# A change to a kernel

A Trainium2 kernel in raw Bass. Each change is traced through the code before it is run; then its result is given, and at the end why.

## The inputs

From the reference program:

~~~python
D_MODEL = 1024
BATCH = 1
SEQ = 512
DEPTH = 2
PLE_DIM = 256
HEAD_DIM = 64
SB_WIDTH = D_MODEL // 4
SB_HEADS = SB_WIDTH // HEAD_DIM
MLA_WIDTH = D_MODEL // 2
MLA_HEADS = MLA_WIDTH // HEAD_DIM
MLA_NOPE_DIM = 64
MLA_ROPE_DIM = 32
MLA_V_DIM = HEAD_DIM
MLA_Q_RANK = 384
MLA_KV_RANK = 256
CONV_WIDTH = D_MODEL // 4
CONV_K = 3
MIX_WIDTH = SB_WIDTH + MLA_WIDTH + CONV_WIDTH
IN_SIZES = (SB_WIDTH, SB_WIDTH, SB_WIDTH,
            MLA_Q_RANK, MLA_KV_RANK, MLA_ROPE_DIM,
            CONV_WIDTH, CONV_WIDTH, CONV_WIDTH)
IN_WIDTH = sum(IN_SIZES)
D_FF = 2816
Q_BLOCK = 128
ROPE_BASE = 10000.0
EPS = 1e-6
NEG_INF = -1e30
DEPTH_2 = 1
POOL_WINDOWS = (2, 4, 8, 16)
POOL_GROUPS = len(POOL_WINDOWS)
POOL_WIDTH = D_MODEL // 2
POOL_GROUP_DIM = POOL_WIDTH // POOL_GROUPS
RNN_WIDTH = D_MODEL
RNN_HEADS = 16
RNN_HEAD_DIM = RNN_WIDTH // RNN_HEADS
RNN_CONV = 4
LRU_C = 8.0
D_FF_2 = 3 * D_MODEL
FFN_CONV = 3
N_BRANCH = 2
RMS_EPS = 1e-6
IN_POOL = POOL_WIDTH
def setup_inputs(seed=0):
    out = dict(first_inputs(seed))
    for name, value in second_inputs(seed + 1).items():
        if name != "x":
            out[name + "_2"] = value
    return out
def setup_inputs(seed=0):
    import zlib
    import numpy as np
    out = dict(_drawn_inputs(seed))
    spreads = {}
    factors = {'g_mla_q': 7.43,
     'g_mla_kv': 4.621,
     'g_ffn2_post': 2.736,
     'g_ple_pre': 3.691,
     'g_mix_post_2': 2.882,
     'pool_scale_2': 3.359,
     'b_rg_gates_2': 50.554,
     'g_ffn_post_2': 3.14,
     'ffn_conv_b_2': 8.0,
     'g_ple_gate_2': 8.0,
     'g_ple_post_2': 6.029,
     'conv_b_2': 3.296}
    for name, (base, spread) in spreads.items():
        noise = np.random.default_rng([zlib.crc32(name.encode()), seed]).standard_normal(out[name].shape)
        drawn = base * np.exp(spread * noise) if base else spread * noise
        out[name] = __import__('jax').numpy.asarray(drawn.astype(out[name].dtype))
    for name, factor in factors.items():
        out[name] = (out[name] * factor).astype(out[name].dtype)
    return out
~~~

## The kernel

This version passes the check below. Parts that the changes do not touch are left out, as marked.

~~~python
from contextlib import ExitStack
import numpy as np
import concourse.bass as bass
from concourse import mybir
F32 = mybir.dt.float32
F32R = mybir.dt.float32r
BF16 = mybir.dt.bfloat16
I32 = mybir.dt.int32
ACT = mybir.ActivationFunctionType
ALU = mybir.AluOpType
AXX = mybir.AxisListType.X
P = 128
T = 512
# ... lines 14 to 16 left out
LAYERS = 2
FF = 2816
FF2 = 3072
# ... lines 20 to 23 left out
UNIT = 1024
# ... lines 25 to 27 left out
ROPE = 32
QK = HD + ROPE
# ... lines 30 to 32 left out
POOL_WINDOWS = (2, 4, 8, 16)
NEG_INF = -1e30
ROPE_BASE = 10000.0
# ... lines 36 to 43 stand in the diff
QUARTERS = {"b11": (0, 0), "sum": (0, 0), "b22": (1, 1), "b21": (1, 0), "third": (0, 1)}
ADDED = {"sum": (0, 1), "third": (1, 1)}
SPLIT_OF = ("b11", "sum", "sum", "b21", "third", "b22", "sum")
# ... lines 47 to 50 left out
    def done(self, *events):
        self.count += self.step
        for event in events:
            assert self.table.get(event, self.count) == self.count, event
            self.table[event] = self.count
        return self.handle, self.step
    def at(self, *event):
        return self.handle, self.table[event] if self.counted else 1
# ... lines 59 to 66 left out
def param_rows():
# ... lines 68 to 70 left out
    second = [[("g_mix_pre_2", 8), ("g_mix_post_2", 8), ("pool_scale_2", 4), ("conv_w_2", 32),
               ("conv_b_2", 8), ("b_rg_gates_2", 16), ("lru_lambda_2", 8), ("g_ffn_pre_2", 8)],
              [("g_ffn_post_2", 8), ("ffn_conv_w_2", 72), ("ffn_conv_b_2", 24), ("g_ple_gate_2", 8),
               ("g_ple_post_2", 8)]]
    return layer, second
# ... lines 76 to 82 stand in the diff
        for s, kind in enumerate(STAGES):
            if kind == "ffn":
# ... lines 85 to 94 left out
    def rows(self, name, layer, first, k, col, width):
        source = self.a[name][layer, first:first + k * P, col:col + width]
        return source.rearrange("(k p) n -> p k n", p=P), (k, width)
    def heads(self, name, layer, first, width, lo, hi):
# ... lines 99 to 110 stand in the diff
            for kp in range(4):
                self.add((s, "gu", g, kp), self.rows(gate, l, kp * 256, 2, g * 256, 256),
# ... lines 113 to 117 left out
        for no, (col, width) in enumerate(((512, 512), (1024, 512), (1440, 512), (1952, 256), (0, 512))):
# ... lines 119 to 149 left out
    def first(self, s):
# ... lines 151 to 158 left out
    def tiles(self):
        own = {u: NSPLIT + i for s in range(len(STAGES)) for i, u in enumerate(self.held(s))}
        own.update({u: 2 * NSPLIT + i for s in (4, 8) for i, u in enumerate(self.first(s)[:2])})
        tile, before, last, ring = [], [], {}, 0
        for u in range(len(self.units)):
            t = own.get(u, ring % NSPLIT)
            ring += u not in own
            tile.append(t)
            before.append(last.get(t))
# ... lines 168 to 174 stand in the diff
        def load(key, parts, slot, stage=None):
            order.append((key, parts, slot, held_by.get(slot), stage))
            slot_of[key], held_by[slot] = slot, key
        for u, parts in enumerate(self.units):
            name = names[u]
            s = name[0]
# ... lines 181 to 187 stand in the diff
                for q in QUARTERS:
# ... lines 189 to 202 left out
def build_program(nc, a, out):
    with ExitStack() as ctx:
# ... lines 205 to 212 left out
        def at(name, shape, dt, offset):
            return nc.alloc_sbuf_tensor_at(name, shape, dt, offset=int(offset))
        def sb(name, shape, dt=F32):
            size = 4
            for n in shape[1:]:
                size *= n
            return at(name, shape, dt, take(size))
# ... lines 220 to 227 left out
        R = sb("R", [P, T])
        RP = sb("RP", [P, T])
        g_at = cursor[0]
        G = [sb(f"G{i}", [P, T]) for i in range(2)]
        U = [sb(f"U{i}", [P, T]) for i in range(2)]
        posi = at("posi", [P, T], I32, g_at)
        ang, turns = U
        rope_at = take(4 * KB)
# ... lines 236 to 238 left out
        par = sb("par", [P, 2 * 75 + 92 + 120])
        first_gains = sb("first_gains", [P, DC])
        eps = sb("eps", [P, 1])
        tiny = sb("tiny", [P, 1])
# ... lines 243 to 253 stand in the diff
        ntri = consts[:, 3 * P:4 * P]
# ... lines 255 to 260 left out
        cosT = at("cosT", [P, T], F32, rope_at)
# ... lines 262 to 272 stand in the diff
        SL = hid_tile("SL", [P, 4, 4, HALF], 64, F32R)
# ... lines 274 to 299 left out
        PTOK = hid_tile("PTOK", [P, 2, T], 44)
# ... lines 301 to 328 left out
        PH = hid_tile("PH", [P, TC, T], 88, F32R)
# ... lines 330 to 336 stand in the diff
        high = sem("s_weights_high")
        low = sem("s_weights_low")
        pe = sem("s_tensor")
        act = sem("s_scalar")
        vec = sem("s_vector")
        pool = sem("s_gpsimd")
        added = {q: sem(f"s_weights_added_{q}", 16) for q in ADDED}
# ... lines 344 to 353 left out
        stored = sem("s_stored", 16)
# ... lines 355 to 361 stand in the diff
        first_row = 0
# ... lines 363 to 366 left out
        for part in second_rows:
# ... lines 368 to 385 left out
        def col2(name, n):
            return par[:, cs[name] + n:cs[name] + n + 1]
        def groups(s):
# ... lines 389 to 394 stand in the diff
            return tile[:].rearrange("p (c t) -> p c t", c=2)
# ... lines 396 to 406 left out
        def raw_of(u):
            if u in product_of:
                s, g, ph = product_of[u]
# ... lines 410 to 422 left out
        def third(bank):
            return ps[bank][:].rearrange("p (u c) -> p u c", u=2)
# ... lines 425 to 434 left out
        def split_high(e, u):
            n = W.size(u)
            if u not in product_of:
                e.wait_ge(*landed[raw_of(u)].at(u))
            else:
                s, g, ph = product_of[u]
                if ph in (1, 4):
                    e.wait_ge(*added[SPLIT_OF[ph]].at(s, g))
                elif ph in (2, 6):
                    e.wait_ge(*vec.at("weight_sum", s, g, ph))
                else:
                    e.wait_ge(*quarter_landed(s, g, SPLIT_OF[ph]))
            tiles_free(e, u)
            e.activation(WH[tile_of[u]][:, 0:n], raw[raw_of(u)][:, 0:n], ACT.Copy).then_inc(*high.done((u,)))
        def split_low(e, u):
            n = W.size(u)
            e.wait_ge(*high.at(u))
            e.tensor_tensor(WL[tile_of[u]][:, 0:n], raw[raw_of(u)][:, 0:n], WH[tile_of[u]][:, 0:n].bitcast(F32),
                            ALU.subtract).then_inc(*low.done((u,)))
# ... lines 454 to 458 left out
        MIX_AHEAD = {s: [W[s, "in", no, kp] for no in range(1, 5) for kp in range(4)] +
# ... lines 460 to 463 left out
        STEPS = MLA_HEADS // 2 * TC
# ... lines 465 to 476 left out
        def sync_program(e):
            for key, parts, slot, earlier, stage in loads:
# ... lines 479 to 484 left out
                for source, shape in parts:
# ... lines 486 to 488 left out
                    k, width = shape
# ... lines 490 to 606 left out
        def tensor_group(e, s, name, units, cols, banks, free, after={}, early=None):
# ... lines 608 to 681 left out
        def group_banks(g):
            return range(4) if g % 2 == 0 else range(4, DC)
# ... lines 684 to 691 left out
        def tensor_first_rows(e, units, operand, ready, free, banks=range(DC)):
# ... lines 693 to 721 left out
        def tensor_last_rows(e, s, units, operand, ready, free, banks=range(DC)):
# ... lines 723 to 725 left out
            for h in range(2):
                order = ([(k, b) for k in held for b in range(4)] + [(k, b) for b in range(4, DC) for k in held]
                         if h == 0 else [(k, b) for b in range(DC) for k in held])
                for k, b in order:
                    u = units[k]
                    if h == 0 and b == 0:
                        e.wait_ge(*low.at(u))
# ... lines 733 to 744 left out
                        tensor_first_squares(e, s)
# ... lines 746 to 752 stand in the diff
        def tensor_seven(e, s, g):
            x, y, z = group_banks(g)[:3]
            x_free, _, z_free, _ = group_free(s, g - 2)
# ... lines 756 to 766 left out
            for ph, (bank, opens, operand, waits) in enumerate(products):
                u = W[s, "seven", g, ph]
                e.wait_ge(*low.at(u))
# ... lines 770 to 776 left out
                last.then_inc(*pe.done(("seven", s, g, ph), ("unit", u)))
        def tensor_ffn(e, s):
            n_groups = groups(s)
            def cols(i, j):
                first = (i % 2) * 512 + j * 256 + (i // 2) * P
                return slice(first, first + P)
            tensor_first_group(e, s, "gate_up0", cols, rows_free(s - 1) if s else [[]] * 4)
            for g in range(1, n_groups):
                if g > 1:
# ... lines 786 to 801 stand in the diff
                             [*group_banks(n_groups), *group_banks(n_groups - 1)])
# ... lines 803 to 806 left out
        def tensor_embeddings(e, s, c, first_bank, free):
            u = W[s, "proj", c]
            e.wait_ge(*low.at(u))
            e.wait_ge(*vec.at("tokens_low", s))
            for i in range(4):
                b = first_bank + i
                for wait in free[i]:
# ... lines 814 to 828 left out
            tensor_group(e, s, "gate", [W[s, "gate", 0, kp] for kp in range(4)], wide, range(4),
                         [[act.at("embedding", s, b)] for b in range(4)], {(3, 1, 0): both_squares})
# ... lines 831 to 883 left out
        def tensor_mix(e, s):
# ... lines 885 to 888 left out
            def keys_rope():
                e.wait_ge(*vec.at("rope_weights", s, DC - 1))
                e.wait_ge(*act.at("x_scale", s))
                for kc in range(DC):
                    rows = slice(kc % 4 * ROPE, kc % 4 * ROPE + ROPE)
# ... lines 894 to 919 left out
            free = [[act.at("lat_exp", s, STEPS - 1, h)] for h in range(2)]
# ... lines 921 to 1178 left out
        def scalar_x_scale(e, s):
            e.wait_ge(*pe.at("x_squares", s))
            inverse_root(e, R[:], ps[7][:], D, "x_scale", s)
        def scalar_x_sum_high(e, s):
            e.wait_ge(*vec.at("x_sum", s))
            e.activation(two(XSH), TZ[:, :, part(0)], ACT.Copy).then_inc(*act.done(("x_sum_high", s)))
# ... lines 1185 to 1299 left out
        def scalar_first_high(e, u, c, *event):
            e.activation(WH[tile_of[u]][:, c], raw[raw_of(u)][:, c], ACT.Copy).then_inc(*high.done(event))
        def scalar_first_input(e, n, columns, *halves):
            e.activation(HH[:, n, columns], X[:, n, columns], ACT.Copy, scale=pre_gain(0, n)).then_inc(*act.done(
                *[("h_high", 0, h, n) for h in halves]))
        def scalar_masks(e):
            e.wait_ge(*consts_in.at("consts"))
            e.wait_ge(*pe.at("warm"))
            for i, c0 in enumerate((0, 5 * P, 6 * P)):
                e.activation(masks[:, i, :], consts[:, c0:c0 + P], ACT.Copy).then_inc(*act.done(("masks", i)))
            e.wait_ge(*act.at("masks", 2))
            e.activation(round_ones[:], ones, ACT.Copy).then_inc(*act.done(("round_ones",)))
        def scalar_tables(e):
            for name, table in (("sin", sinT), ("cos", cosT)):
# ... lines 1314 to 1320 stand in the diff
                e.activation(HF[:, (n + 4) % DC, :], X[:, n, :], ACT.Copy, scale=pre_gain(s, n)).then_inc(*act.done(
# ... lines 1322 to 1327 left out
        def scalar_sum_high(e, s, i):
            e.wait_ge(*vec.at("input_sum", s, i))
            if s == 0 and i == 0:
                e.wait_ge(*low.at(FIRST - 1))
            e.activation(SH[:, i, :, :], SF[:, i, :, :], ACT.Copy).then_inc(*act.done(("input_high", s, i)))
        def scalar_copy(e, s, g, name, ph, bank, target, *waits):
            e.wait_ge(*pe.at("seven", s, g, ph))
            for wait in waits:
                e.wait_ge(*wait)
            e.activation(target, third(bank), ACT.Copy).then_inc(*act.done((name, s, g)))
        def scalar_silu(e, s, g, j):
            e.wait_ge(*vec.at("evacuated", s, g, 2 * j))
# ... lines 1340 to 1358 stand in the diff
                scalar_full(e, s, *range(5))
            scalar_full(e, s, 5)
            split_high(e, ahead[1])
# ... lines 1362 to 1402 stand in the diff
                    scalar_hidden_high(e, s, 1)
# ... lines 1404 to 1453 stand in the diff
            e.wait_ge(*tokens_in.at("tokens", s))
            if s == LAST:
                e.wait_ge(*pe.at("unit", W[s - 1, "down", 15]))
            e.activation(token_high(s)[:], tokens[:], ACT.Copy).then_inc(*act.done(("tokens_high", s)))
        def scalar_sigmoid(e, s, n, columns, event):
            e.wait_ge(*vec.at("gated", *event[1:]))
            e.activation(Y[:, n, columns], Y[:, n, columns], ACT.Sigmoid).then_inc(*act.done(event))
        def scalar_ple(e, s):
# ... lines 1462 to 1467 left out
            def wide_square(n):
# ... lines 1469 to 1471 left out
                e.activation(SQ_WIDE[1 - n % 2][:] if n else U[0][:], Y[:, n, :], ACT.Square).then_inc(*act.done(
# ... lines 1473 to 1525 left out
        def scalar_mix(e, s):
            ahead = list(MIX_AHEAD[s])
# ... lines 1528 to 1556 left out
        def scalar_attention(e, s):
# ... lines 1558 to 1565 left out
            def q_nope(b):
                e.wait_ge(*pe.at("q_nope", s, b))
                for q in range(2):
                    e.activation(QM[0:HD, 2 * b + q, :], ps[b][q * HD:(q + 1) * HD, :], ACT.Copy,
                                 scale=QK ** -0.5).then_inc(*act.done(("q_nope", s, b) if q else ("q_nope", s, b, 0)))
# ... lines 1571 to 1774 left out
        def stt(e, o, in0, scalar, in1, op0, op1):
            return e.scalar_tensor_tensor(out=o, in0=in0, scalar=scalar, in1=in1, op0=op0, op1=op1)
# ... lines 1777 to 1815 left out
        def vector_tables(e):
            e.wait_ge(*pos_in.at("positions"))
            e.tensor_copy(ang[:], posi[:]).then_inc(*vec.done(("angle", 0)))
            e.wait_ge(*consts_in.at("consts"))
            e.wait_ge(*vec.at("angle", 0))
            e.tensor_scalar(ang[:], ang[:], inv, None, ALU.mult).then_inc(*vec.done(("angle",)))
            for name, t, quarter in (("sin", sinT, 0.0), ("cos", cosT, 0.25)):
                e.wait_ge(*(vec.at("angle") if name == "sin" else vec.at("sin")))
                e.tensor_scalar(turns[:], ang[:], 1.0 / TWO_PI, quarter, ALU.mult, ALU.add).then_inc(*vec.done((name, 0)))
                e.wait_ge(*vec.at(name, 0))
                e.tensor_scalar(turns[:], turns[:], MAGIC, MAGIC, ALU.add, ALU.subtract).then_inc(*vec.done((name, 1)))
                e.wait_ge(*vec.at(name, 1))
                stt(e, t[:], turns[:], -C1, ang[:], ALU.mult, ALU.add).then_inc(*vec.done((name, 2)))
                for i, c in enumerate((-C2, -C3)):
                    e.wait_ge(*vec.at(name, 2 + i))
                    stt(e, t[:], turns[:], c, t[:], ALU.mult, ALU.add).then_inc(*vec.done((name, 3 + i)))
                e.wait_ge(*vec.at(name, 4))
                e.tensor_scalar(t[:], t[:], quarter * TWO_PI, 3.1415925, ALU.add, ALU.min).then_inc(*vec.done((name, 5)))
                e.wait_ge(*vec.at(name, 5))
                e.tensor_scalar(t[:], t[:], -3.1415925, None, ALU.max).then_inc(*vec.done((name,)))
# ... lines 1836 to 1854 left out
        def vector_x_sum_low(e, s):
            e.wait_ge(*act.at("x_sum_high", s))
            e.tensor_tensor(two(XSL), TZ[:, :, part(0)], two(XSH).bitcast(F32), ALU.subtract).then_inc(*vec.done(
                ("x_sum_low", s)))
# ... lines 1859 to 1896 left out
        def vector_end(e, s):
# ... lines 1898 to 1940 left out
        def vector_tokens(e, s, tokens):
            e.wait_ge(*act.at("tokens_high", s))
            e.tensor_tensor(token_low(s)[:], tokens[:], token_high(s)[:].bitcast(F32), ALU.subtract).then_inc(*vec.done(
                ("tokens_low", s)))
        def scaled(e, o, bank, s, *event):
            return e.tensor_tensor(o, ps[bank][:], R[:], ALU.mult).then_inc(*vec.done(event))
# ... lines 1947 to 1966 left out
        def vector_sum_low(e, s, i):
            e.wait_ge(*act.at("input_high", s, i))
# ... lines 1969 to 1975 stand in the diff
            target = raw_quarter(s, g, "sum")
            e.tensor_tensor(target[:], target[:], raw_quarter(s, g, other)[:], ALU.add).then_inc(*vec.done(
                ("weight_sum", s, g, ph)))
        def vector_gate_scale(e, s, g, j):
            e.wait_ge(*pe.at(f"gate_up{g}", s, 2 * j))
            scaled(e, G[j][:], group_banks(g)[2 * j], s, "evacuated", s, g, 2 * j)
# ... lines 1982 to 1996 stand in the diff
                e.wait_ge(*act.at("c21", s, g))
                e.wait_ge(*vec.at("c22", s, g))
# ... lines 1999 to 2017 stand in the diff
            vector_sums(e, s, True)
            vector_variance(e, s)
            e.wait_ge(*act.at("x_scale", s))
# ... lines 2021 to 2026 stand in the diff
                vector_tokens(e, s + 1, PTOK)
# ... lines 2028 to 2031 left out
            for i in range(3):
                split_low(e, after_seven(s, 1, i))
                if i < 2:
# ... lines 2035 to 2052 stand in the diff
                split_low(e, after_seven(s, g, 0))
                if g == last:
# ... lines 2055 to 2058 left out
                    vector_hidden_low(e, s, 1)
                vector_weight_sum(e, s, g + 1, 2)
# ... lines 2061 to 2139 stand in the diff
                ("gated", *event)))
        def vector_gated(e, s, n, columns, gate, *events):
            e.wait_ge(*act.at("gate", *gate))
            e.tensor_tensor(Y[:, n, columns], Y[:, n, columns], E[:, n, columns], ALU.mult).then_inc(*vec.done(*events))
        def vector_ple(e, s):
# ... lines 2145 to 2155 left out
            e.wait_ge(*act.at("x_scale", s))
# ... lines 2157 to 2267 left out
        def vector_mix(e, s):
            ahead = list(MIX_AHEAD[s])
# ... lines 2270 to 2361 left out
            e.tensor_tensor(CV[:, 4 + j, :], CV[:, 4 + j, :], CV[:, j, :], ALU.mult).then_inc(*vec.done(("conv", s, j)))
# ... lines 2363 to 2512 left out
        def vector_mix2(e, s):
# ... lines 2514 to 2670 left out
            fetch(4)
# ... lines 2672 to 2684 stand in the diff
            for s, kind in enumerate(STAGES):
                if s in SEVEN:
# ... lines 2687 to 2707 left out
        def gpsimd_mix2(e, s):
            for g in range(4):
                width = POOL_WINDOWS[g]
# ... lines 2711 to 2734 left out
        def _(e):
            sync_program(e)
        @block.scalar
        def _(e):
            scalar_program(e)
        @block.vector
        def _(e):
            vector_program(e)
        @block.gpsimd
        def _(e):
            gpsimd_program(e)
        @block.tensor
        def _(e):
# ... lines 2748 to 2755 left out
def constant_table():
# ... lines 2757 to 2775 left out
    c[:, 8 * P + 17 + ROPE:] = c[:, 7 * P:8 * P].reshape(P, 4, ROPE).sum(1)
    return c
# ... lines 2778 to 2785 stand in the diff
    v["x"] = np.ascontiguousarray(x.reshape(P, DC, T).transpose(1, 0, 2))
    for name in ("p", "p_2"):
# ... lines 2788 to 2793 stand in the diff
    for name in [name for name, _ in layer] + [name for part in second for name, _ in part]:
# ... lines 2795 to 2810 left out
~~~

## The check

Each version is built for the chip and then run in the instruction-level simulator with its race detector on. The run must end, and the outputs must be finite and agree with the reference within bounds. A version can fail by a data race, a semaphore race, a deadlock, NaN or inf, wrong values, a read of memory that it has not written, or a refusal by the build. The simulator fills memory that was never written with NaN and refuses most reads of bytes that still belong to an earlier tile.

## Change 1, to the kernel above

~~~diff
--- before.py
+++ after.py
@@ -36,8 +36,7 @@
 CONSTS = 8 * P + 1 + 16 + 64
 KB = 1024
 HALF = T // 2
-SEVEN = (0, 2, 4, 6)
-SEVEN_GROUPS = range(2, 11)
+SEVEN = (0, 2, 4, 6, 9)
 PHASES = 7
 SUM_PRODUCTS = (1, 2, 4, 5)
 EXTRA = 4
@@ -76,7 +75,9 @@
 STAGES = ("ffn", "mix", "ffn", "ple") * LAYERS + ("mix2", "ffn", "ple")
 LAST = len(STAGES) - 1
 def layer_of(s):
-    return s // 4
+    return s // 4 if s < 8 else 0
+def seven_groups(s):
+    return range(2, (FF2 if s > 8 else FF) // 256)
 class Weights:
     def __init__(self, a):
         self.a, self.units, self.place = a, [], {}
@@ -99,12 +100,12 @@
         source = self.a[name][layer, first:first + P, :].rearrange("p (h c) -> p h c", c=width)
         return source[:, :, lo:hi], (MLA_HEADS, hi - lo)
     def ffn(self, s):
-        l = layer_of(s) if s < 8 else 0
+        l = layer_of(s)
         gate, up, down, width, shift = (
             ("w_up_2", "w_up_2", "w_down_2", FF2, FF2) if s > 8 else
             ("w1_gate", "w1_up", "w1_down", FF, 0) if s % 4 == 0 else ("w2_gate", "w2_up", "w2_down", FF, 0))
         for g in range(width // 256):
-            if s in SEVEN and g in SEVEN_GROUPS:
+            if g in seven_groups(s):
                 for ph in range(PHASES):
                     self.add((s, "seven", g, ph))
                 continue
@@ -168,7 +169,8 @@
             last[t] = u
         return tile, before
     def quarter(self, s, g, q):
-        return self.a["w1_quarters" if s % 4 == 0 else "w2_quarters"][layer_of(s), g, q[0], q[1]]
+        name = "up_quarters" if s > 8 else "w1_quarters" if s % 4 == 0 else "w2_quarters"
+        return self.a[name][layer_of(s), g, q[0], q[1]]
     def loads(self):
         names = {u: key for key, u in self.place.items()}
         order, slot_of, held_by, turn, queue = [], {}, {}, 0, []
@@ -181,7 +183,7 @@
             if name[1] == "seven":
                 if name[3]:
                     continue
-                first = name[2] == SEVEN_GROUPS[0]
+                first = name[2] == seven_groups(s)[0]
                 if first:
                     queue = [NRAW + FIRST + EXTRA - 1, turn, 1 - turn, *range(NRAW + FIRST, NRAW + FIRST + EXTRA - 1)]
                     untouched = set(queue[3:])
@@ -243,11 +245,10 @@
         first_means = sb("first_means", [P, 16])
         stats = sb("stats", [P, 12])
         masks = sb("masks", [P, 3, P], BF16)
-        fw_cols = sb("fw_cols", [P, 4, 2])
         spare_raw = sb("spare_raw", [P, UNIT])
         Q5C = sb("Q5C", [P, 2, HALF])
         VE = sb("VE", [P, T])
-        C = at("C", [P, 2, 2, 2, HALF], F32, g_at)
+        C = at("C", [P, 2, 2, T], F32, g_at)
         ident = consts[:, 0:P]
         ones = consts[:, P:2 * P]
         nones = consts[:, 2 * P:3 * P]
@@ -262,11 +263,9 @@
         sinT = at("sinT", [P, T], F32, rope_at + 2 * KB)
         def hid_tile(name, shape, kb, dt=F32):
             return at(name, shape, dt, hid_at + kb * KB)
-        HIDH = hid_tile("HIDH", [P, 24, T], 0, F32R)
-        HIDL = hid_tile("HIDL", [P, 24, T], 48, F32R)
-        HIDF = hid_tile("HIDF", [P, 22, T], 0)
-        HIDL_LOW = hid_tile("HIDL_LOW", [P, 22, T], 0, F32R)
-        HIDH_HIGH = hid_tile("HIDH_HIGH", [P, 22, T], 48, F32R)
+        HIDF = hid_tile("HIDF", [P, 24, T], 0)
+        HIDL_LOW = hid_tile("HIDL_LOW", [P, 24, T], 0, F32R)
+        HIDH_HIGH = hid_tile("HIDH_HIGH", [P, 24, T], 48, F32R)
         HF = hid_tile("HF", [P, DC, T], 8)
         SH = hid_tile("SH", [P, 4, 4, HALF], 48, F32R)
         SF = hid_tile("SF", [P, 4, 4, HALF], 64)
@@ -330,7 +329,7 @@
         gate_blocks = hid_tile("gate_blocks", [P, DC, P], 88)
         pw = at("pw", [P, TC, P], F32, rope_at)
         lam = at("lam", [P, 3, 8], F32, rope_at + 2 * KB)
-        CG = [at(f"CG{j}", [P, T], F32, rope_at + 2 * KB * j) for j in range(2)]
+        CG = at("CG", [P, 2, T], F32, rope_at)
         banks = ctx.enter_context(nc.psum_tensor("banks", [P, DC, T], F32))
         ps = [banks[:, i, :] for i in range(DC)]
         landed = [sem(f"s_weights_landed{i}", 16) for i in range(NRAW + FIRST + EXTRA)]
@@ -355,7 +354,7 @@
         W = Weights(a)
         tile_of, before_in_tile = W.tiles()
         loads, slot_of = W.loads()
-        product_of = {W[s, "seven", g, ph]: (s, g, ph) for s in SEVEN for g in SEVEN_GROUPS for ph in range(PHASES)}
+        product_of = {W[s, "seven", g, ph]: (s, g, ph) for s in SEVEN for g in seven_groups(s) for ph in range(PHASES)}
         first_units = [W.first(s) for s in range(len(STAGES))]
         layer_rows, second_rows = param_rows()
         cp, cs, widths = {}, {}, []
@@ -389,6 +388,8 @@
             return (FF2 if s > 8 else FF) // 256
         def part(h):
             return slice(h * HALF, (h + 1) * HALF)
+        def quadrant(t, j):
+            return C[:, :, j, part(t)]
         def pair(tile, m, h):
             return tile[:, 2 * m:2 * m + 2, part(h)]
         def two(tile):
@@ -746,7 +747,7 @@
         def wide(i, j):
             return slice(j * 512 + i * P, j * 512 + i * P + P)
         def group_free(s, g):
-            if s in SEVEN and g in SEVEN_GROUPS:
+            if g in seven_groups(s):
                 return [[act.at("c21", s, g)], [act.at("c11", s, g)], [vec.at("c12", s, g)],
                         [vec.at("evacuated", s, g % 2, 3)]]
             return [[vec.at("evacuated", s, g, i)] for i in range(4)]
@@ -786,16 +787,14 @@
                     free = group_free(s, g - 2)
                 else:
                     free = (second_free(s - 1) if s else [[], [], []]) + [[act.at("x_scale", s)]]
-                    if s in SEVEN:
-                        free[3].append(vec.at("variance", s))
-                if s in SEVEN and g in SEVEN_GROUPS:
+                    free[3].append(vec.at("variance", s))
+                if g in seven_groups(s):
                     tensor_seven(e, s, g)
                     continue
                 tensor_group(e, s, f"gate_up{g}", [W[s, "gu", g, kp] for kp in range(4)], cols, group_banks(g), free,
                              early=(lambda: tensor_x_squares(e, s)) if g == 1 else None)
             tensor_last_rows(e, s, [W[s, "down", k] for k in range(2 * n_groups)],
-                             lambda k: ((HIDH_HIGH if s in SEVEN else HIDH)[:, k, :],
-                                        (HIDL_LOW if s in SEVEN else HIDL)[:, k, :]),
+                             lambda k: (HIDH_HIGH[:, k, :], HIDL_LOW[:, k, :]),
                              lambda k: [vec.at("hidden_low", s, k)],
                              [group_free(s, n_groups - (1 if b in group_banks(n_groups - 1) else 2))[b % 4]
                               for b in range(DC)],
@@ -1314,7 +1313,7 @@
                 e.wait_ge(*vec.at(name))
                 e.activation(table[:], table[:], ACT.Sin).then_inc(*act.done((name,)))
         def after_seven(s, g, i):
-            return W[s, "seven", g + 1, i] if g < SEVEN_GROUPS[-1] else W[s, "down", i]
+            return W[s, "seven", g + 1, i] if g < seven_groups(s)[-1] else W[s, "down", i]
         def scalar_full(e, s, *chunks):
             for n in chunks:
                 e.wait_ge(*vec.at("x", s, 1, n // 2) if s else vec.at("h_low", 0, 1, n))
@@ -1340,19 +1339,43 @@
             e.activation(G[j][:], G[j][:], ACT.Silu).then_inc(*act.done(("gate", s, g, j)))
         def scalar_silu_half(e, s, g, t):
             e.wait_ge(*vec.at("gate_scaled", s, g, t))
-            e.activation(C[:, 0, t, :, :], C[:, 0, t, :, :], ACT.Silu).then_inc(*act.done(("gate_half", s, g, t)))
+            e.activation(C[:, 0, :, part(t)], C[:, 0, :, part(t)], ACT.Silu).then_inc(*act.done(("gate_half", s, g, t)))
+        def scalar_tap(e, s, g, j, columns, gate, *event):
+            e.activation(CG[:, j, columns], gate, ACT.Identity, bias=col2("ffn_conv_b_2", 2 * g + j),
+                         scale=col2("ffn_conv_w_2", 48 + 2 * g + j)).then_inc(*act.done(event))
+        def scalar_taps(e, s, g):
+            for j in range(2):
+                e.wait_ge(*vec.at("evacuated", s, g, 2 * j))
+                if g:
+                    e.wait_ge(*vec.at("hidden", s, 2 * g - 2 + j))
+                scalar_tap(e, s, g, j, slice(0, T), G[j][:], "tap", s, g, j)
+        def scalar_taps_half(e, s, g, t):
+            e.wait_ge(*vec.at("gate_scaled", s, g, t))
+            e.wait_ge(*(vec.at("hidden", s, 3) if g == seven_groups(s)[0] else vec.at("hidden_half", s, g - 1, t)))
+            for j in range(2):
+                scalar_tap(e, s, g, j, part(t), C[:, 0, j, part(t)], "tap_half", s, g, t, j)
+        def scalar_gelu(e, s, g, j):
+            e.wait_ge(*vec.at("gate_conv", s, g, j))
+            e.activation(CG[:, j, :], CG[:, j, :], ACT.Gelu_apprx_tanh).then_inc(*act.done(("gate", s, g, j)))
+        def scalar_gelu_half(e, s, g, t):
+            e.wait_ge(*vec.at("gate_conv_half", s, g, t))
+            e.activation(CG[:, :, part(t)], CG[:, :, part(t)], ACT.Gelu_apprx_tanh).then_inc(*act.done(
+                ("gate_half", s, g, t)))
+        def first_half_read(s, g):
+            return vec.at("gate_conv_half", s, g, 1) if s > 8 else vec.at("hidden_half", s, g, 0)
         def scalar_hidden_high(e, s, k):
             e.wait_ge(*vec.at("hidden", s, k))
             if k < 16:
-                e.wait_ge(*pe.at("seven", s, SEVEN_GROUPS[-1], SUM_PRODUCTS[k % 8 // 2]))
+                e.wait_ge(*pe.at("seven", s, seven_groups(s)[-1], SUM_PRODUCTS[k % 8 // 2]))
             else:
-                e.wait_ge(*low.at(W[s, "seven", SEVEN_GROUPS[-1], 6]))
+                e.wait_ge(*low.at(W[s, "seven", seven_groups(s)[-1], 6]))
             e.activation(HIDH_HIGH[:, k, :], HIDF[:, k, :], ACT.Copy).then_inc(*act.done(("hidden_high", s, k)))
         def scalar_c21(e, s, g):
-            scalar_copy(e, s, g, "c21", 6, group_banks(g)[0], C[:, :, 1, 0, :])
-        def scalar_seven(e, s):
+            scalar_copy(e, s, g, "c21", 6, group_banks(g)[0], quadrant(1, 0))
+        def scalar_ffn(e, s):
+            conv = s > 8
             ahead = [W[s, "gu", 1, kp] for kp in range(4)]
-            last = SEVEN_GROUPS[-1]
+            last = seven_groups(s)[-1]
             split_high(e, ahead[0])
             scalar_x_sum_high(e, s)
             if s == 0:
@@ -1362,41 +1385,57 @@
             scalar_full(e, s, 6, 7)
             scalar_x_scale(e, s)
             split_high(e, ahead[2])
+            if conv:
+                scalar_taps(e, s, 0)
             split_high(e, ahead[3])
             if s in (2, 6):
                 scalar_tokens(e, s + 1, PTOK)
-            scalar_silu(e, s, 0, 0)
-            scalar_silu(e, s, 0, 1)
+            for j in range(2):
+                if conv:
+                    scalar_gelu(e, s, 0, j)
+                else:
+                    scalar_silu(e, s, 0, j)
             scalar_sum_high(e, s, 0)
             scalar_sum_high(e, s, 1)
             for i in range(3):
                 split_high(e, after_seven(s, 1, i))
                 if i < 2:
                     scalar_sum_high(e, s, 2 + i)
-            for g in SEVEN_GROUPS:
+            for g in seven_groups(s):
                 x, y, z = group_banks(g)[:3]
-                first = g == SEVEN_GROUPS[0]
+                first = g == seven_groups(s)[0]
                 if not first:
                     scalar_c21(e, s, g - 1)
+                    if conv:
+                        scalar_gelu_half(e, s, g - 1, 0)
                 split_high(e, W[s, "seven", g, 3])
-                if first:
+                if conv and first:
+                    scalar_taps(e, s, 1)
+                elif conv:
+                    scalar_taps_half(e, s, g - 1, 1)
+                elif first:
                     scalar_silu(e, s, 1, 0)
                     scalar_silu(e, s, 1, 1)
                 else:
                     scalar_silu_half(e, s, g - 1, 1)
                 scalar_copy(e, s, g, "p1", 0, x, third(y), group_free(s, g - 2)[1][0])
                 split_high(e, W[s, "seven", g, 4])
+                if conv and first:
+                    scalar_gelu(e, s, 1, 0)
+                    scalar_gelu(e, s, 1, 1)
+                elif conv:
+                    scalar_gelu_half(e, s, g - 1, 1)
                 scalar_copy(e, s, g, "q5", 1, z, Q5C[:], *([] if first else [vec.at("c22", s, g - 1)]))
                 split_high(e, W[s, "seven", g, 5])
-                scalar_copy(e, s, g, "u2", 2, x, C[:, :, 0, 1, :],
-                            vec.at("hidden", s, 3) if first else vec.at("hidden_half", s, g - 1, 0))
+                scalar_copy(e, s, g, "u2", 2, x, quadrant(0, 1), *((vec.at("hidden", s, 3),) if first else (
+                    vec.at("hidden_half", s, g - 1, 0), first_half_read(s, g - 1))))
                 split_high(e, W[s, "seven", g, 6])
-                scalar_copy(e, s, g, "c11", 3, y, C[:, :, 0, 0, :],
-                            vec.at("hidden", s, 3) if first else vec.at("hidden_half", s, g - 1, 0))
+                scalar_copy(e, s, g, "c11", 3, y, quadrant(0, 0), *((vec.at("hidden", s, 3),) if first else (
+                    vec.at("hidden_half", s, g - 1, 0), first_half_read(s, g - 1))))
                 split_high(e, after_seven(s, g, 0))
                 if g == last:
                     scalar_hidden_high(e, s, 0)
-                scalar_copy(e, s, g, "u3", 4, x, C[:, :, 1, 1, :],
+                scalar_copy(e, s, g, "u3", 4, x, quadrant(1, 1),
                             vec.at("hidden", s, 3) if first else vec.at("hidden_half", s, g - 1, 1))
                 split_high(e, after_seven(s, g, 1))
                 if g == last:
@@ -1404,50 +1443,25 @@
                 split_high(e, after_seven(s, g, 2))
                 if g == last:
                     scalar_hidden_high(e, s, 2)
-                scalar_silu_half(e, s, g, 0)
+                if conv:
+                    scalar_taps_half(e, s, g, 0)
+                else:
+                    scalar_silu_half(e, s, g, 0)
             scalar_c21(e, s, last)
-            scalar_silu_half(e, s, last, 1)
-            for k in range(3, FF // P):
+            if conv:
+                scalar_gelu_half(e, s, last, 0)
+                scalar_taps_half(e, s, last, 1)
+                scalar_gelu_half(e, s, last, 1)
+            else:
+                scalar_silu_half(e, s, last, 1)
+            rows = 2 * groups(s)
+            for k in range(3, rows):
                 split_high(e, W[s, "down", k])
-                for n in range(2 * k - 3, min(2 * k - 1, FF // P)):
+                for n in range(2 * k - 3, min(2 * k - 1, rows)):
                     scalar_hidden_high(e, s, n)
                 if s == 0 and k == 10:
                     scalar_tables(e)
-            scalar_end(e, s)
-        def scalar_ffn(e, s):
-            if s in SEVEN:
-                scalar_seven(e, s)
-                return
-            n_groups = groups(s)
-            second = s > 8
-            for g in range(n_groups):
-                ahead = ([W[s, "gu", g + 1, kp] for kp in range(4)] if g < n_groups - 1 else
-                         [W[s, "down", k] for k in range(4)])
-                if g == 1 and s in (2, 6):
-                    scalar_tokens(e, s + 1, PTOK)
-                for kp in range(3):
-                    if g == 0 and kp == 1:
-                        scalar_x_sum_high(e, s)
-                    if g == 0 and kp == 2:
-                        scalar_x_scale(e, s)
-                    split_high(e, ahead[kp])
-                for j in range(2):
-                    if second:
-                        e.wait_ge(*vec.at("gate_conv", s, g, j, 0))
-                        e.activation(CG[j][:], CG[j][:], ACT.Gelu_apprx_tanh).then_inc(*act.done(("gate", s, g, j)))
-                    else:
-                        e.wait_ge(*vec.at("evacuated", s, g, 2 * j))
-                        e.activation(G[j][:], G[j][:], ACT.Silu).then_inc(*act.done(("gate", s, g, j)))
-                split_high(e, ahead[3])
-                for j in range(2):
-                    e.wait_ge(*vec.at("hidden", s, 2 * g + j))
-                    e.activation(HIDH[:, 2 * g + j, :], U[j][:], ACT.Copy).then_inc(*act.done(
-                        ("hidden_high", s, 2 * g + j)))
-            for k in range(4, 2 * n_groups):
-                split_high(e, W[s, "down", k])
-                if s == 0 and k == 10:
-                    scalar_tables(e)
-                if s == LAST - 1 and k == 20:
+                if conv and k == 20:
                     scalar_tokens(e, LAST, PTOK2)
             scalar_end(e, s)
         def scalar_tokens(e, s, tokens):
@@ -1969,7 +1983,7 @@
             e.tensor_tensor(SL[:, i, :, :], SF[:, i, :, :], SH[:, i, :, :].bitcast(F32), ALU.subtract).then_inc(
                 *vec.done(("input_low", s, i)))
         def vector_weight_sum(e, s, g, ph):
-            if g > SEVEN_GROUPS[-1]:
+            if g not in seven_groups(s):
                 return
             other = {2: "b22", 6: "b21"}[ph]
             e.wait_ge(*quarter_landed(s, g, other))
@@ -1982,15 +1996,15 @@
         def vector_hidden(e, s, g, j):
             e.wait_ge(*act.at("gate", s, g, j))
             e.wait_ge(*pe.at(f"gate_up{g}", s, 2 * j + 1))
-            e.tensor_tensor(HIDF[:, 2 * g + j, :], G[j][:], ps[group_banks(g)[2 * j + 1]][:], ALU.mult).then_inc(
+            e.tensor_tensor(HIDF[:, 2 * g + j, :], CG[:, j, :] if s > 8 else G[j][:], ps[group_banks(g)[2 * j + 1]][:], ALU.mult).then_inc(
                 *vec.done(("evacuated", s, g, 2 * j + 1), ("hidden", s, 2 * g + j)))
         def vector_c22(e, s, g):
             e.wait_ge(*act.at("u3", s, g))
-            e.tensor_tensor(C[:, :, 1, 1, :], Q5C[:], C[:, :, 1, 1, :], ALU.subtract).then_inc(*vec.done(("c22", s, g)))
+            e.tensor_tensor(quadrant(1, 1), Q5C[:], quadrant(1, 1), ALU.subtract).then_inc(*vec.done(("c22", s, g)))
         def vector_c12(e, s, g):
             e.wait_ge(*act.at("u2", s, g))
             e.wait_ge(*pe.at("seven", s, g, 5))
-            e.tensor_tensor(C[:, :, 0, 1, :], third(group_banks(g)[2]), C[:, :, 0, 1, :], ALU.subtract).then_inc(
+            e.tensor_tensor(quadrant(0, 1), third(group_banks(g)[2]), quadrant(0, 1), ALU.subtract).then_inc(
                 *vec.done(("c12", s, g)))
         def vector_half_scale(e, s, g, t):
             if t:
@@ -1999,19 +2013,43 @@
             else:
                 e.wait_ge(*act.at("c11", s, g))
                 e.wait_ge(*vec.at("c12", s, g))
-            e.tensor_tensor(C[:, 0, t, :, :], C[:, 0, t, :, :], R[:, part(t)].unsqueeze(1).to_broadcast([P, 2, HALF]),
-                            ALU.mult).then_inc(*vec.done(("gate_scaled", s, g, t)))
+            gates = C[:, 0, :, part(t)]
+            e.tensor_tensor(gates, gates, R[:, part(t)].unsqueeze(1).to_broadcast([P, 2, HALF]), ALU.mult).then_inc(
+                *vec.done(("gate_scaled", s, g, t)))
         def vector_half_hidden(e, s, g, t):
             e.wait_ge(*act.at("gate_half", s, g, t))
-            e.tensor_tensor(HIDF[:, 2 * g:2 * g + 2, part(t)], C[:, 0, t, :, :], C[:, 1, t, :, :], ALU.mult).then_inc(
+            gates = (CG if s > 8 else C[:, 0])[:, :, part(t)]
+            e.tensor_tensor(HIDF[:, 2 * g:2 * g + 2, part(t)], gates, C[:, 1, :, part(t)], ALU.mult).then_inc(
                 *vec.done(("hidden_half", s, g, t), *([("hidden", s, 2 * g), ("hidden", s, 2 * g + 1)] if t else [])))
         def vector_hidden_low(e, s, k):
             e.wait_ge(*act.at("hidden_high", s, k))
             e.tensor_tensor(HIDL_LOW[:, k, :], HIDF[:, k, :], HIDH_HIGH[:, k, :].bitcast(F32), ALU.subtract).then_inc(
                 *vec.done(("hidden_low", s, k)))
-        def vector_seven(e, s):
+        def vector_conv(e, s, g):
+            for j in range(2):
+                e.wait_ge(*act.at("tap", s, g, j))
+                for k, sh in ((1, 1), (0, 2)):
+                    if k == 0:
+                        e.wait_ge(*vec.at("gate_tap", s, g, j))
+                    stt(e, CG[:, j, sh:T], G[j][:, 0:T - sh], col2("ffn_conv_w_2", 24 * k + 2 * g + j), CG[:, j, sh:T],
+                        ALU.mult, ALU.add).then_inc(*vec.done(("gate_tap" if k else "gate_conv", s, g, j)))
+        def vector_conv_half(e, s, g, t):
+            for k, sh in ((1, 1), (0, 2)):
+                for j in range(2):
+                    if k:
+                        e.wait_ge(*act.at("tap_half", s, g, t, j))
+                    else:
+                        e.wait_ge(*vec.at("gate_tap_half", s, g, t, j))
+                    columns = slice(HALF if t else sh, T if t else HALF)
+                    before = slice(columns.start - sh, columns.stop - sh)
+                    stt(e, CG[:, j, columns], C[:, 0, j, before], col2("ffn_conv_w_2", 24 * k + 2 * g + j),
+                        CG[:, j, columns], ALU.mult, ALU.add).then_inc(*vec.done(
+                            ("gate_tap_half", s, g, t, j) if k else ("gate_conv_half", s, g, t) if j else
+                            ("gate_conv_first", s, g, t)))
+        def vector_ffn(e, s):
+            conv = s > 8
             ahead = [W[s, "gu", 1, kp] for kp in range(4)]
-            last = SEVEN_GROUPS[-1]
+            last = seven_groups(s)[-1]
             split_low(e, ahead[0])
             vector_x_sum_low(e, s)
             split_low(e, ahead[1])
@@ -2021,6 +2059,8 @@
             vector_gate_scale(e, s, 0, 0)
             vector_gate_scale(e, s, 0, 1)
             split_low(e, ahead[2])
+            if conv:
+                vector_conv(e, s, 0)
             vector_sums(e, s, False)
             split_low(e, ahead[3])
             if s in (2, 6):
@@ -2035,18 +2075,30 @@
                     if i:
                         vector_weight_sum(e, s, 2, 2)
                     vector_sum_low(e, s, 2 + i)
-            for g in SEVEN_GROUPS:
-                if g == SEVEN_GROUPS[0]:
+            for g in seven_groups(s):
+                first = g == seven_groups(s)[0]
+                if first:
                     vector_gate_scale(e, s, 1, 0)
                     vector_gate_scale(e, s, 1, 1)
                     split_low(e, W[s, "seven", g, 3])
+                    if conv:
+                        vector_conv(e, s, 1)
+                        split_low(e, W[s, "seven", g, 4])
                     vector_hidden(e, s, 1, 0)
                     vector_hidden(e, s, 1, 1)
+                elif conv:
+                    vector_half_scale(e, s, g - 1, 1)
+                    vector_half_hidden(e, s, g - 1, 0)
+                    split_low(e, W[s, "seven", g, 3])
+                    vector_conv_half(e, s, g - 1, 1)
+                    split_low(e, W[s, "seven", g, 4])
+                    vector_half_hidden(e, s, g - 1, 1)
                 else:
                     vector_half_scale(e, s, g - 1, 1)
                     split_low(e, W[s, "seven", g, 3])
                     vector_half_hidden(e, s, g - 1, 1)
-                split_low(e, W[s, "seven", g, 4])
+                if not conv:
+                    split_low(e, W[s, "seven", g, 4])
                 split_low(e, W[s, "seven", g, 5])
                 vector_weight_sum(e, s, g, 6)
                 split_low(e, W[s, "seven", g, 6])
@@ -2061,79 +2113,26 @@
                 vector_c12(e, s, g)
                 vector_half_scale(e, s, g, 0)
                 split_low(e, after_seven(s, g, 2))
-                vector_half_hidden(e, s, g, 0)
+                if conv:
+                    vector_conv_half(e, s, g, 0)
+                else:
+                    vector_half_hidden(e, s, g, 0)
             vector_hidden_low(e, s, 2)
             vector_half_scale(e, s, last, 1)
+            if conv:
+                vector_half_hidden(e, s, last, 0)
+                vector_conv_half(e, s, last, 1)
             vector_half_hidden(e, s, last, 1)
-            for k in range(3, FF // P):
+            rows = 2 * groups(s)
+            for k in range(3, rows):
                 split_low(e, W[s, "down", k])
-                for n in range(2 * k - 3, min(2 * k - 1, FF // P)):
+                for n in range(2 * k - 3, min(2 * k - 1, rows)):
                     vector_hidden_low(e, s, n)
                 if s == 0 and k == 10:
                     vector_tables(e)
-            vector_end(e, s)
-        def vector_ffn(e, s):
-            if s in SEVEN:
-                vector_seven(e, s)
-                return
-            n_groups = groups(s)
-            second = s > 8
-            for g in range(n_groups):
-                ahead = ([W[s, "gu", g + 1, kp] for kp in range(4)] if g < n_groups - 1 else
-                         [W[s, "down", k] for k in range(4)])
-                if g == 1 and s in (2, 6):
-                    vector_tokens(e, s + 1, PTOK)
-                for kp in range(3):
-                    if g == 0 and kp == 1:
-                        vector_x_sum_low(e, s)
-                    split_low(e, ahead[kp])
-                if g == 0:
-                    e.wait_ge(*act.at("x_scale", s))
-                if second:
-                    vector_conv_columns(e, s, g)
-                for j in range(2):
-                    if g and second:
-                        e.wait_ge(*vec.at("gate_conv", s, g - 1, j, 2))
-                    e.wait_ge(*pe.at(f"gate_up{g}", s, 2 * j))
-                    scaled(e, G[j][:], group_banks(g)[2 * j], s, "evacuated", s, g, 2 * j)
-                    if g:
-                        e.wait_ge(*act.at("hidden_high", s, 2 * g - 2 + j))
-                    e.wait_ge(*pe.at(f"gate_up{g}", s, 2 * j + 1))
-                    scaled(e, U[j][:], group_banks(g)[2 * j + 1], s, "evacuated", s, g, 2 * j + 1)
-                    if second:
-                        vector_conv(e, s, g, j)
-                split_low(e, ahead[3])
-                for j in range(2):
-                    e.wait_ge(*act.at("gate", s, g, j))
-                    e.wait_ge(*vec.at("evacuated", s, g, 2 * j + 1))
-                    e.tensor_tensor(U[j][:], U[j][:], (CG if second else G)[j][:], ALU.mult).then_inc(*vec.done(
-                        ("hidden", s, 2 * g + j)))
-                for j in range(2):
-                    k = 2 * g + j
-                    e.wait_ge(*act.at("hidden_high", s, k))
-                    e.tensor_tensor(HIDL[:, k, :], U[j][:], HIDH[:, k, :].bitcast(F32), ALU.subtract
-                                    ).then_inc(*vec.done(("hidden_low", s, k)))
-            for k in range(4, 2 * n_groups):
-                split_low(e, W[s, "down", k])
-                if s == 0 and k == 10:
-                    vector_tables(e)
-                if s == LAST - 1 and k == 20:
+                if conv and k == 20:
                     vector_tokens(e, LAST, PTOK2)
             vector_end(e, s)
-        def vector_conv_columns(e, s, g):
-            taps = par[:, cs["ffn_conv_w_2"]:cs["ffn_conv_w_2"] + 72].rearrange("p (k c) -> p k c", k=3)
-            bias = cs["ffn_conv_b_2"] + 2 * g
-            e.tensor_copy(fw_cols[:, 0:3, :], taps[:, :, 2 * g:2 * g + 2]).then_inc(*vec.done(("conv_taps", g)))
-            e.tensor_copy(fw_cols[:, 3, :], par[:, bias:bias + 2]).then_inc(*vec.done(("conv_bias", g)))
-        def vector_conv(e, s, g, j):
-            e.wait_ge(*vec.at("evacuated", s, g, 2 * j))
-            e.wait_ge(*vec.at("conv_bias", g))
-            e.tensor_scalar(CG[j][:], G[j][:], fw_cols[:, 2, j:j + 1], fw_cols[:, 3, j:j + 1], ALU.mult, ALU.add
-                            ).then_inc(*vec.done(("gate_conv", s, g, j, 2)))
-            for k, sh in ((1, 1), (0, 2)):
-                e.wait_ge(*vec.at("gate_conv", s, g, j, k + 1))
-                stt(e, CG[j][:, sh:T], G[j][:, 0:T - sh], fw_cols[:, k, j:j + 1], CG[j][:, sh:T], ALU.mult, ALU.add
-                    ).then_inc(*vec.done(("gate_conv", s, g, j, k)))
         def vector_gate(e, s, n, columns, *event, bank=None):
             e.wait_ge(*pe.at("gate", *event))
             e.tensor_tensor(Y[:, n, columns], ps[n if bank is None else bank][:, columns], R[:, columns], ALU.mult).then_inc(*vec.done(
@@ -2672,13 +2671,14 @@
             assert not ahead
             vector_end(e, s)
         def gpsimd_weight_sums(e, s):
-            for g in SEVEN_GROUPS:
+            for g in seven_groups(s):
                 for q, other in ADDED.items():
                     e.wait_ge(*quarter_landed(s, g, q))
-                    if g > SEVEN_GROUPS[0]:
+                    if g > seven_groups(s)[0]:
                         e.wait_ge(*added[q].at(s, g - 1))
                     elif s:
-                        e.wait_ge(*added[q].at(s - 2, SEVEN_GROUPS[-1]))
+                        before = SEVEN[SEVEN.index(s) - 1]
+                        e.wait_ge(*added[q].at(before, seven_groups(before)[-1]))
                     e.dma_start(raw_quarter(s, g, q)[:], W.quarter(s, g, other), accum_op=ALU.add).then_inc(
                         *added[q].done((s, g)))
         def gpsimd_program(e):
@@ -2778,8 +2778,9 @@
 def by_columns(v):
     return v.T.reshape(-1, P, v.shape[0]).transpose(1, 0, 2)
 def quarters(gate, up):
-    both = np.stack([gate, up], 1).reshape(LAYERS, 2, 4, 2, P, FF // 256, 2, P)
-    return np.ascontiguousarray(both.transpose(0, 5, 3, 6, 4, 1, 2, 7)).reshape(LAYERS, FF // 256, 2, 2, P, UNIT)
+    layers, _, width = gate.shape
+    both = np.stack([gate, up], 1).reshape(layers, 2, 4, 2, P, width // 256, 2, P)
+    return np.ascontiguousarray(both.transpose(0, 5, 3, 6, 4, 1, 2, 7)).reshape(layers, width // 256, 2, 2, P, UNIT)
 def layout(inputs):
     v = {name: np.ascontiguousarray(inputs[name]) for name in INPUTS}
     x = by_columns(v["x"][0])
@@ -2788,6 +2789,7 @@
         v[name] = np.ascontiguousarray(np.stack([by_columns(one[0]) for one in v[name]]))
     for name in ("w1", "w2"):
         v[name + "_quarters"] = quarters(v[name + "_gate"], v[name + "_up"])
+    v["up_quarters"] = quarters(v["w_up_2"][:, :, :FF2], v["w_up_2"][:, :, FF2:])
     layer, second = param_rows()
     rows = [v[name][l].reshape(k, P) for l in range(LAYERS) for name, k in layer]
     rows += [v[name][0].reshape(k, P) for part in second for name, k in part]
~~~

### Trace

1. Hunks in order.
   - `SEVEN` gains 9, and `seven_groups(s)` replaces the constant: 2..10 for width 2816, 2..11 for 3072.
   - `ffn`, `quarter`, `loads` and `product_of` follow it. `up_quarters` is a new DRAM source.
   - `fw_cols` goes. `C` becomes `[P,2,2,T]` at `g_at`.
   - `HIDH`/`HIDL` go. `HIDF`, `HIDL_LOW` and `HIDH_HIGH` get 24 rows. `CG` becomes one `[P,2,T]` tile at `rope_at`.
   - `group_free`, the variance wait and the down operands lose the non-seven case.
   - Scalar gains taps, gelu halves and `first_half_read`. Vector gains `vector_conv` and `vector_conv_half`.
   - The old ffn bodies go, gpsimd's predecessor comes from `SEVEN`, and `quarters` takes its sizes from the array.

2. Does the new `C` cover the same bytes? `[P,2,2,512]` fp32 is 8 KiB, as before, over G and U. The old index was (gate/up, t, j, 256). `quadrant(t, j)` is `C[:, :, j, part(t)]`. c21 was `[1,0]` and is `quadrant(1,0)`; u2 `[0,1]`, c11 `[0,0]` and u3 `[1,1]` correspond too. `C[:,0,j,:]` now equals `G[j]`. `half_scale` and `half_hidden` select `[:, :, part(t)]`, shape [P,2,256], matching `HIDF[:, 2g:2g+2, part(t)]`.

3. Rows: `HIDF` runs 0 to 48 KiB and `HIDH_HIGH` 48 to 96. Rows 22 and 23 lie on `PTOK` (44 to 48), but `PTOK` is split only at s 2 and 6, whose `rows` is 22. `HF` at 8 to 24 KiB overlaps rows 4..11, first written by group 2's hidden halves, which come after the full chunks and sums in Vector's order. `SH` at 48 is 16 KiB, four blocks of two rows each; `k % 8 // 2` picks the product reading that block. Rows 16..23 wait for the low split of the last unit 6.

4. Loop tails. With 24 rows, k=3 gives n=3,4; k=4 gives 5,6; k=12 gives 21,22; k=13 gives 23; k=14 gives none. Rows 0..2 are done inside the last group. For 22 rows k=12 gives 21 alone. All rows are covered once.

5. Down banks: with n_groups=12 the order is 0..3 then 4..7. Banks 4..7 take `group_free(9, 11)`: c21, c11, c12 and `evacuated` of group 1 index 3. Banks 0..3 take group 10 and `evacuated` of group 0 index 3. Seven groups use only three of their four banks, so bank 7 was last read by `vector_hidden(1,1)`, which signals that event.

6. Full-width conv. `scalar_tap` writes all of `CG[:, j]` after `evacuated`. Vector waits on `tap`, writes columns 1..511 and signals `gate_tap`; the k=0 pass waits on it before reading them and signals `gate_conv`. Gelu waits on that. Group 1's tap waits on `hidden(s, j)`, so Vector has finished reading `CG[:, j]`. `G[j]` is rescaled for group 1 after `vector_hidden(0)`, whose gate wait implies both stt reads ended. The tap's read of `G[j]` precedes gelu on Scalar.

7. Half conv, t=0: columns 1..255 read 0..254, then 2..255 read 0..253. t=1: columns 256..511 read 255..510, then 254..509. The second half therefore reads the first half of `C` late. Can group g+1 overwrite it first? u2 and c11 write `quadrant(0, ·)` and wait on `hidden_half(g-1,0)` and `first_half_read`, which for s > 8 is `gate_conv_half(s, g-1, 1)`. That event is the last of the four stts, at j=1, k=0. Vector's c12 follows u2. The t=1 quadrant is protected by `hidden_half(g-1,1)` before u3; c21 of the group comes after u3 on Scalar.

8. `CG` halves: `tap_half(g,t)` waits for `hidden_half(g-1,t)`, or `hidden(s,3)` at group 2. The t=1 stts touch only `CG` columns 256..511, and gates come from `C`, not the gelu result. So the values match the causal three-tap convolution.

9. Do Scalar and Vector wait in a circle, middle trip g=5? Scalar: c21(4), gelu(4,0), high 3, taps(4,1), p1, high 4, gelu(4,1), q5, high 5, u2. Vector: conv(4,0) earlier, then scale(4,1) after c21, hidden(4,0) after gelu, low 3, conv(4,1) after taps, low 4, hidden(4,1). Each wait points at something already passable. p1 needs product 0, split in the previous trip. At the trip's end, high of next 2 precedes taps(5,0), which needs scale(5,0); Vector emits that before its low of next 2. No cycle.

10. First trip, g=2: Vector scales group 1, low 3, conv(1), low 4, hidden(1,·). Scalar: high 3, taps(1), p1, high 4, gelu(1,·). p1 needs `evacuated(0,1)`, given by `vector_hidden(0,0)`. Last trip, g=11: Scalar does c21, gelu 0, taps 1, gelu 1; Vector does scale 1, hidden 0, conv 1, hidden 1. These interleave cleanly. Stage start: taps(0) follow high ahead[2], and Vector's conv(0) follows the matching low.

11. New operands: `ffn_conv_w_2` has 72 columns, indexed 24k + 2g + j, largest 48+23=71; the bias has 24. Both are `[P,1]` fp32 scalars in SBUF, and the Trainium skill's ScalarE page allows scale and bias as per-partition pointers. Their writers are in left-out lines; the deleted columns code read the same `par` region, but only on Vector. Scalar's tap waits on a late Vector count from stage 9. Which engine fills `par` is not printed.

12. `CG` overlies `pw` and `lam`. Scalar writes it after `evacuated(9,0,0)`, which follows stage 9's first PE group, so PE reads of `pw` are past. Vector's `lam` reads are earlier in its count.

13. `quarters`: w_up_2 sliced at FF2 gives (1,1024,3072), reshaped to (1,2,4,2,128,12,2,128), whose product agrees. Gate-first order agrees with the `ffn` shift. gpsimd at s=9 waits for `added` of (6, 10), the actual preceding increment.

14. Tokens for the last stage: Scalar waits for down unit 15, so rows 0..15 of both arrays are read, the same bytes after the swap of high and low. Where `PTOK2` lies, the stage wait of the extra raw slots and the DRAM declaration of `up_quarters` are left out; nothing printed contradicts them.

15. Up is now unscaled by R in stage 9, as in the other seven stages. The compensation in `vector_end` is left out; the printed variance wait and `vector_variance` now cover stage 9.

16. No printed line leads to a fault. The riskiest access is the t=1 conv read of `C` column 255 and its neighbours, closed by `first_half_read`. What risk remains sits in unprinted aliases such as `PTOK2` and the extra raw tiles. The forecast is a pass.

Verdict before the run: it passes the check (chance of passing: 74 in 100).

### Result

The version passed the check. It also gave the right result on a Trainium2 chip.

## Why change 1 passed

A near version read memory that it had not written, or went out of bounds:

~~~text
RuntimeError: Attempt to read data for sbuf tensor G0_64 (id: 21) accessed memory that's potentially conflicting with
  - C_81 (line 216, 
~~~

From that version to this one:

~~~diff
--- before.py
+++ after.py
@@ -1341,6 +1341,6 @@
             e.wait_ge(*vec.at("gate_scaled", s, g, t))
             e.activation(C[:, 0, :, part(t)], C[:, 0, :, part(t)], ACT.Silu).then_inc(*act.done(("gate_half", s, g, t)))
-        def scalar_tap(e, s, g, j, columns, *event):
-            e.activation(CG[:, j, columns], G[j][:, columns], ACT.Identity, bias=col2("ffn_conv_b_2", 2 * g + j),
+        def scalar_tap(e, s, g, j, columns, gate, *event):
+            e.activation(CG[:, j, columns], gate, ACT.Identity, bias=col2("ffn_conv_b_2", 2 * g + j),
                          scale=col2("ffn_conv_w_2", 48 + 2 * g + j)).then_inc(*act.done(event))
         def scalar_taps(e, s, g):
@@ -1349,10 +1349,10 @@
                 if g:
                     e.wait_ge(*vec.at("hidden", s, 2 * g - 2 + j))
-                scalar_tap(e, s, g, j, slice(0, T), "tap", s, g, j)
+                scalar_tap(e, s, g, j, slice(0, T), G[j][:], "tap", s, g, j)
         def scalar_taps_half(e, s, g, t):
             e.wait_ge(*vec.at("gate_scaled", s, g, t))
             e.wait_ge(*(vec.at("hidden", s, 3) if g == seven_groups(s)[0] else vec.at("hidden_half", s, g - 1, t)))
             for j in range(2):
-                scalar_tap(e, s, g, j, part(t), "tap_half", s, g, t, j)
+                scalar_tap(e, s, g, j, part(t), C[:, 0, j, part(t)], "tap_half", s, g, t, j)
         def scalar_gelu(e, s, g, j):
             e.wait_ge(*vec.at("gate_conv", s, g, j))
@@ -2043,5 +2043,5 @@
                     columns = slice(HALF if t else sh, T if t else HALF)
                     before = slice(columns.start - sh, columns.stop - sh)
-                    stt(e, CG[:, j, columns], G[j][:, before], col2("ffn_conv_w_2", 24 * k + 2 * g + j),
+                    stt(e, CG[:, j, columns], C[:, 0, j, before], col2("ffn_conv_w_2", 24 * k + 2 * g + j),
                         CG[:, j, columns], ALU.mult, ALU.add).then_inc(*vec.done(
                             ("gate_tap_half", s, g, t, j) if k else ("gate_conv_half", s, g, t) if j else
~~~

The easiest place to break is the gate data of the seven-product groups in stage 9. `C = at("C", [P, 2, 2, T], F32, g_at)` lies over G and U, so `C[:, 0, j, :]` covers the bytes of `G[j]`. Groups 0 and 1 write those bytes as G. From group 2 on, the quadrants are written as C.

The near version kept the waits but read `G[j][:, columns]` in the tap and `G[j][:, before]` in the convolution. Its message reports a read of `G0_64` conflicting with `C_81`. It names no instruction, so the first half tap of group 2 is only the likely reader. The passing lines read `C[:, 0, j, part(t)]` and `C[:, 0, j, before]`, while the full-width taps still pass `G[j][:]`. The rule comes from the message and the check's description: the simulator refuses most reads of bytes that another tile wrote last.

Order is the other risk. The t=1 convolution reads columns 254 and 255 of the first half. `first_half_read` makes u2 and c11 of the next group wait for `gate_conv_half` of t=1, signalled by the last of four operations. That rule comes from the code. Removing that wait is not run.

The trace in hindsight. The forecast was right. Step 7, with its check of the late first-half read, carries most of it. Step 2 says `C[:,0,j,:]` "now equals `G[j]`": true for the bytes, but no step asked under which tile they may be read, which is the fault of the near version. Step 1 is false where it says `group_free` and others "lose the non-seven case": `group_free` drops only the `s in SEVEN` test and still returns the `evacuated` events for groups 0 and 1. Steps 11, 12, 14 and 15 rested on left-out lines for the writer of `par`, the readers of `pw` and `lam`, the place of `PTOK2`, and the scaling in `vector_end`. The pass settles these for the simulator, and the chip gave the right result.

To carry over. When a path is moved onto a tile that shares bytes with older tiles, check for each read which tile name last wrote those bytes. For a shifted read across a half boundary, check that the next writer of the earlier half waits for it.
